# A change to a kernel

A Trainium2 kernel in Tile. Each change is traced through the code before it is run; then its result is given, and at the end why.

## The inputs

From the reference program:

~~~python
D_MODEL = 1024
BATCH = 1
SEQ = 1024
DEPTH = 1
HEAD_DIM = 64
SWA_HEADS = 8
SWA_KV_HEADS = 2
SWA_WINDOW = 128
DSA_HEADS = 8
DSA_KV_RANK = 128
IDX_HEADS = 8
IDX_DIM = 64
IDX_TOPK_MAX = 256
DSA_QBLOCK = 128
REL_BUCKETS = 32
REL_MAX_DIST = 128
N_SELF_HEADS = SWA_HEADS + DSA_HEADS
MEM_LEN = 256
MEM_HEADS = 4
MEM_HEAD_DIM = D_MODEL // MEM_HEADS
D_FF = 4 * D_MODEL
DN_ALPHA = (2.0 * DEPTH) ** 0.25
DN_BETA = (8.0 * DEPTH) ** -0.25
LN_EPS = 1e-5
NEG_INF = -1e30
IN_SPLITS = (SWA_HEADS * HEAD_DIM,
             SWA_KV_HEADS * HEAD_DIM,
             SWA_KV_HEADS * HEAD_DIM,
             DSA_HEADS * HEAD_DIM,
             DSA_KV_RANK,
             IDX_HEADS * IDX_DIM,
             IDX_DIM,
             IDX_HEADS)
D_IN = sum(IN_SPLITS)
MIX_WIDTH = (SWA_HEADS + DSA_HEADS) * HEAD_DIM
kernel_name = "hybrid_swa_sink_dsa_deepnorm_block"
~~~

The reference program's inputs, by name, type and shape:

~~~text
x: float32 [1, 1024, 1024]
mem: float32 [1, 256, 1024]
ln_emb_g: float32 [1024]
ln_emb_b: float32 [1024]
w_in: float32 [1, 1024, 1992]
b_in: float32 [1, 1992]
swa_sinks: float32 [1, 8]
dsa_kv_norm_g: float32 [1, 128]
dsa_w_uk: float32 [1, 8, 128, 64]
dsa_w_uv: float32 [1, 8, 128, 64]
idx_k_ln_g: float32 [1, 64]
idx_k_ln_b: float32 [1, 64]
rel_bias: float32 [32, 16]
w_o: float32 [1, 1024, 1024]
b_o: float32 [1, 1024]
ln1_g: float32 [1, 1024]
ln1_b: float32 [1, 1024]
xa_wq: float32 [1, 1024, 1024]
xa_bq: float32 [1, 1024]
xa_wkv: float32 [1, 1024, 2048]
xa_bkv: float32 [1, 2048]
xa_wo: float32 [1, 1024, 1024]
xa_bo: float32 [1, 1024]
ln2_g: float32 [1, 1024]
ln2_b: float32 [1, 1024]
w_up: float32 [1, 1024, 4096]
b_up: float32 [1, 4096]
w_down: float32 [1, 4096, 1024]
b_down: float32 [1, 1024]
ln3_g: float32 [1, 1024]
ln3_b: float32 [1, 1024]
~~~

## The kernel

This version passes the check below.

~~~python
import math
from contextlib import ExitStack
import concourse.bass as bass
import concourse.tile as tile
from concourse import mybir
from concourse._compat import with_exitstack
from concourse.masks import make_identity
F32 = mybir.dt.float32
F32R = mybir.dt.float32r
BF = mybir.dt.bfloat16
I32 = mybir.dt.int32
AF = mybir.ActivationFunctionType
OP = mybir.AluOpType
AX = mybir.AxisListType
T, D, M = 1024, 1024, 256
P = 128
KT = D // P
NB = T // P
H = 8
TOPK = 256
EPS = 1e-5
NEG = -1e30
ALPHA = 2.0 ** 0.25
BUCKETS = 32
@with_exitstack
def kernel_body(ctx: ExitStack, tc: tile.TileContext, x, mem, ln_emb_g, ln_emb_b, w_in, b_in,
                      swa_sinks, dsa_kv_norm_g, dsa_w_uk, dsa_w_uv, idx_k_ln_g, idx_k_ln_b, rel_bias,
                      w_o, b_o, ln1_g, ln1_b, xa_wq, xa_bq, xa_wkv, xa_bkv, xa_wo, xa_bo, ln2_g, ln2_b,
                      w_up, b_up, w_down, b_down, ln3_g, ln3_b, bucket_rows, out):
    nc = tc.nc
    PE, ACT, DVE, POOL, SP = nc.tensor, nc.scalar, nc.vector, nc.gpsimd, nc.sync
    x, mem, out = x[0], mem[0], out[0]
    w_in, w_o, xa_wq, xa_wkv, xa_wo, w_up, w_down = (w[0] for w in (w_in, w_o, xa_wq, xa_wkv, xa_wo, w_up, w_down))
    dsa_w_uk, dsa_w_uv = dsa_w_uk[0], dsa_w_uv[0]
    def pool(name, bufs=1, **kw):
        return ctx.enter_context(tc.tile_pool(name=name, bufs=bufs, **kw))
    def sub_pool(name, side=None):
        st = ExitStack()
        kw = {} if side is None else {"side": side}
        return st, st.enter_context(tc.tile_pool(name=name, bufs=1, reuse_waits="tile", **kw))
    pers = pool("pers")
    dram = pool("dram", space=bass.MemoryType.DRAM)
    def psum_pool(name):
        st = ExitStack()
        return st, st.enter_context(tc.tile_pool(name=name, bufs=1, space=bass.MemoryType.PSUM, reuse_waits="tile"))
    pst, psum = psum_pool("psa")
    def f(ap):
        return ap.bitcast(F32)
    def row_src(v, off, n, parts=P):
        return bass.AP(tensor=v.tensor, offset=v.offset + off, ap=[[0, parts], [1, n]])
    def rows(pl, v, off, n, tag="row", bufs=3):
        r = pl.tile([P, n], F32, name="row", tag=tag, bufs=bufs)
        SP.dma_start(r, row_src(v, off, n))
        return r
    def mm(o, a, b, start, stop):
        PE.matmul(o, a, b, start=start, stop=stop)
    def mm3(o, pairs, first=True, last=True):
        n = len(pairs)
        for i, (ah, al, bh, bl) in enumerate(pairs):
            mm(o, ah, bh, first and i == 0, False)
            mm(o, ah, bl, False, False)
            mm(o, al, bh, False, last and i == n - 1)
    ident = pers.tile([P, P], F32)
    make_identity(nc, ident)
    neg_half = pers.tile([P, 1], F32)
    DVE.memset(neg_half, -0.5)
    def rstd_of(pl, var, n=1, scale=1.0):
        r = pl.tile([P, n], F32, name="rstd", bufs=4)
        DVE.tensor_scalar(r, var, scale, EPS, op0=OP.mult, op1=OP.add)
        POOL.tensor_tensor(out=r, in0=r, in1=neg_half[:, 0:1].to_broadcast([P, n]), op=OP.pow)
        return r
    def norm_rows(pl, src, o, g, b, width):
        ch = (width + 511) // 512
        st = pl.tile([P, ch, 6], F32, name="bst", bufs=3)
        for c in range(ch):
            DVE.bn_stats(st[:, c], src[:, c * 512:min(width, c * 512 + 512)])
        mv = pl.tile([P, 2], F32, name="mv", bufs=3)
        DVE.bn_aggr(mv, st)
        r = rstd_of(pl, mv[:, 1:2])
        DVE.scalar_tensor_tensor(o, src, mv[:, 0:1], g, op0=OP.subtract, op1=OP.mult)
        DVE.scalar_tensor_tensor(o, o, r[:, 0:1], b, op0=OP.mult, op1=OP.add)
    pw = pool("pw", side="right")
    def wload(src, r0, nk, c0, nc_, pool_only=False):
        h = pw.tile([P, nk, nc_], F32R, name="wh", bufs=2)
        l = pw.tile([P, nk, nc_], F32R, name="wl", bufs=2)
        step = min(nk, 1024 // nc_)
        for k in range(0, nk, step):
            raw = pw.tile([P, step, nc_], F32, name="wr", bufs=2)
            r = r0 + k * P
            SP.dma_start(raw, src[r:r + step * P, c0:c0 + nc_].rearrange("(k p) c -> p k c", p=P))
            if pool_only:
                POOL.tensor_scalar(h[:, k:k + step], raw, 1.0, 1.0, op0=OP.mult, op1=OP.mult)
            else:
                ACT.activation(h[:, k:k + step], raw, AF.Copy)
            POOL.tensor_tensor(out=l[:, k:k + step], in0=raw, in1=f(h[:, k:k + step]), op=OP.subtract)
        return h, l
    NCOL = 77
    colst = pers.tile([P, NCOL], F32)
    sinkn = pers.tile([P, 8], F32)
    iwt = pers.tile([P, NB, 8], F32)
    ast, pa = sub_pool("pa")
    cT = pa.tile([P, 2, T], F32R)
    SCO = {}
    o0 = 0
    for n in range(2, NB):
        SCO[n] = o0
        o0 += (n + 1) * P
    xst, px = sub_pool("px")
    xT = px.tile([P, KT, 2, T], F32R)
    st0, p0 = sub_pool("p0")
    x0_d = dram.tile([NB, P, D], F32)
    kT_d = dram.tile([KT, P, M], F32)
    vwo_d = dram.tile([D, D], F32)
    va_d = dram.tile([NB, P, P], F32)
    ik_d = dram.tile([2, 64, T], F32)
    ka_d = dram.tile([2, 2, 64, T], F32)
    qa_d = dram.tile([H, 2, 64, T], F32)
    qb_d = dram.tile([H, 2, 64, T], F32)
    kb_d = dram.tile([H, 2, 64, T], F32)
    o_d = dram.tile([8, 2, P, T], F32)
    bias_d = dram.tile([2, 8, P, 384], F32)
    brow_d = dram.tile([2, 8, 384], F32)
    cr = p0.tile([NCOL, P], F32)
    for j0, v, off, n in ((0, b_in, 0, 5), (5, b_in, 768, 4), (9, b_in, 1408, 4), (13, xa_bq, 0, 8),
                          (21, xa_bkv, 0, 8), (29, b_up, 0, 32), (61, ln_emb_g, 0, 8), (69, ln_emb_b, 0, 8)):
        SP.dma_start(cr[j0:j0 + n], bass.AP(tensor=v.tensor, offset=v.offset + off, ap=[[P, n], [1, P]]))
    cv = p0.tile([8, P], F32)
    SP.dma_start(cv, bass.AP(tensor=xa_bkv.tensor, offset=xa_bkv.offset + D, ap=[[P, 8], [1, P]]))
    colv = pers.tile([P, 8], F32)
    def tables():
        pc = psum.tile([P, 512], F32, name="tr", bufs=3)
        PE.transpose(pc[:, :NCOL], cr, ident[:NCOL, :NCOL])
        PE.transpose(pc[:, 128:136], cv, ident[:8, :8])
        DVE.tensor_copy(colst, pc[:, :NCOL])
        DVE.tensor_copy(colv, pc[:, 128:136])
    C_QA, C_KA, C_QB, C_IQ, C_XQ, C_XK, C_UP, C_EG, C_EB = 0, 4, 5, 9, 13, 21, 29, 61, 69
    def bias_rows():
        tab = p0.tile([BUCKETS, 16], F32, name="tab")
        SP.dma_start(tab, rel_bias)
        oneh = p0.tile([BUCKETS, P + 1], F32, name="oneh")
        SP.dma_start(oneh, bucket_rows)
        SP.dma_start(sinkn, row_src(swa_sinks, 0, 8))
        DVE.tensor_scalar(sinkn, sinkn, -1.0, None, op0=OP.mult)
        for gidx in range(2):
            pb = psum.tile([P, 512], F32, name="mm", bufs=2)
            mm(pb[:8, :P + 1], tab[:, gidx * 8:gidx * 8 + 8], oneh, True, True)
            br = p0.tile([8, 384], F32, name="br", bufs=2)
            DVE.memset(br, NEG)
            if gidx == 0:
                DVE.tensor_copy(br[:, P:2 * P], pb[:8, :P])
            else:
                far = p0.tile([8, 1], F32, name="far")
                DVE.tensor_copy(far, pb[:8, P:P + 1])
                DVE.memset(br[:, 0:P], 0.0)
                DVE.tensor_scalar(br[:, P:2 * P], pb[:8, :P], far, None, op0=OP.subtract)
            SP.dma_start(brow_d[gidx], br)
            SP.dma_start(bias_d[gidx], bass.AP(tensor=brow_d.tensor, offset=brow_d[gidx].offset, ap=[[384, 8], [0, P], [1, 384]]))
    def bias_tile(pl, gidx, h, nh, bufs=2):
        bt = pl.tile([P, nh, 256], F32, name="bt%d" % gidx, bufs=bufs)
        s = bias_d[gidx, h]
        SP.dma_start(bt, bass.AP(tensor=s.tensor, offset=s.offset + 127, ap=[[383, P], [384 * P, nh], [1, 256]]))
        return bt
    xin = []
    def load_x(tb):
        xi = p0.tile([P, D], F32, name="xin", bufs=4)
        SP.dma_start(xi, x[tb * P:(tb + 1) * P])
        xin.append(xi)
    def norm_x(tb):
        st = p0.tile([P, 2, 6], F32, name="bst", bufs=3)
        for c in range(2):
            DVE.bn_stats(st[:, c], xin[tb][:, c * 512:c * 512 + 512])
        mv = p0.tile([P, 2], F32, name="mv", bufs=3)
        DVE.bn_aggr(mv, st)
        r = rstd_of(p0, mv[:, 1:2])
        nm = p0.tile([P, 1], F32, name="nm", bufs=3)
        DVE.tensor_scalar(nm, mv[:, 0:1], r[:, 0:1], -1.0, op0=OP.mult, op1=OP.mult)
        xn = p0.tile([P, D], F32, name="xn", bufs=6)
        ACT.activation(xn, xin[tb], AF.Identity, scale=r[:, 0:1], bias=nm[:, 0:1])
        SP.dma_start(x0_d[tb], xn)
        return xn
    for tb in range(6):
        load_x(tb)
    tables()
    TW = 328
    TC = ((0, 640, 128), (128, 1280, 128), (256, 1920, 72))
    traw = p0.tile([P, KT, TW], F32)
    btok = p0.tile([P, TW], F32)
    for d0, s0, n in TC:
        SP.dma_start(traw[:, :, d0:d0 + n], w_in[:, s0:s0 + n].rearrange("(k p) c -> p k c", p=P))
        SP.dma_start(btok[:, d0:d0 + n], row_src(b_in, s0, n))
    th = p0.tile([P, KT, TW], F32R)
    tl = p0.tile([P, KT, TW], F32R)
    for k in range(0, KT, 4):
        ACT.activation(th[:, k:k + 4], traw[:, k:k + 4], AF.Copy)
        POOL.tensor_tensor(out=tl[:, k:k + 4], in0=traw[:, k:k + 4], in1=f(th[:, k:k + 4]), op=OP.subtract)
    gk = rows(p0, dsa_kv_norm_g, 0, P, tag="row2")
    gi = rows(p0, idx_k_ln_g, 0, 64, tag="row2")
    bi = rows(p0, idx_k_ln_b, 0, 64, tag="row2")
    def tok_cols(tb):
        p = psum.tile([P, 512], F32, name="mm", bufs=2)
        mm3(p[:, :TW], [(xT[:, k, 0, tb * P:tb * P + P], xT[:, k, 1, tb * P:tb * P + P], th[:, k], tl[:, k])
                        for k in range(KT)])
        tk = p0.tile([P, TW], F32, name="tk", bufs=2)
        DVE.tensor_tensor(out=tk, in0=p[:, :TW], in1=btok, op=OP.add)
        SP.dma_start(va_d[tb], tk[:, 0:P])
        DVE.tensor_scalar(iwt[:, tb], tk[:, 320:328], 8.0 ** -0.5, None, op0=OP.mult)
        sq = p0.tile([P, P], F32, name="sq", bufs=2)
        ss = p0.tile([P, 1], F32, name="ss", bufs=2)
        ACT.activation(sq, tk[:, P:2 * P], AF.Square, accum_out=ss)
        r = rstd_of(p0, ss, 1, 1.0 / P)
        ci = p0.tile([P, P + 64], F32, name="ci", bufs=2)
        DVE.scalar_tensor_tensor(ci[:, 0:P], tk[:, P:2 * P], r[:, 0:1], gk, op0=OP.mult, op1=OP.mult)
        norm_rows(p0, tk[:, 256:320], ci[:, P:P + 64], gi, bi, 64)
        pt = psum.tile([P, 512], F32, name="lg", bufs=3)
        PE.transpose(pt[:, 0:P], ci[:, 0:P], ident)
        PE.transpose(pt[0:64, P:2 * P], ci[:, P:P + 64], ident)
        h = cT[:, 0, tb * P:tb * P + P]
        ACT.activation(h, pt[:, 0:P], AF.Copy)
        DVE.tensor_tensor(out=cT[:, 1, tb * P:tb * P + P], in0=pt[:, 0:P], in1=f(h), op=OP.subtract)
        ikt = p0.tile([64, 2, P], F32R, name="ikt", bufs=2)
        ACT.activation(ikt[:, 0], pt[0:64, P:2 * P], AF.Copy)
        DVE.tensor_tensor(out=ikt[:, 1], in0=pt[0:64, P:2 * P], in1=f(ikt[:, 0]), op=OP.subtract)
        SP.dma_start(ik_d[:, :, tb * P:tb * P + P].rearrange("l p t -> p l t"), f(ikt))
    def x_half(half, xns):
        for k in range(KT):
            p = psum.tile([P, 4, P], F32, name="tr", bufs=3)
            for i in range(4):
                PE.transpose(p[:, i], xns[i][:, k * P:(k + 1) * P], ident)
            t = p0.tile([P, 512], F32, name="xt", bufs=2)
            ACT.activation(t, p.rearrange("p i q -> p (i q)"), AF.Identity, scale=colst[:, C_EG + k:C_EG + k + 1],
                           bias=colst[:, C_EB + k:C_EB + k + 1])
            h = xT[:, k, 0, half * 512:half * 512 + 512]
            ACT.activation(h, t, AF.Copy)
            DVE.tensor_tensor(out=xT[:, k, 1, half * 512:half * 512 + 512], in0=t, in1=f(h), op=OP.subtract)
    for tb in (6, 7):
        load_x(tb)
    x_half(0, [norm_x(tb) for tb in range(4)])
    xns = [norm_x(tb) for tb in range(4, 8)]
    for tb in range(4):
        tok_cols(tb)
    x_half(1, xns)
    for tb in range(4, 8):
        tok_cols(tb)
    bias_rows()
    st0.close()
    HALVES = ((0, 512), (512, 512))
    pm = pool("pm", side="right", reuse_waits="tile")
    sst, psc = sub_pool("psc", "right")
    sc = psc.tile([P, o0], F32)
    fst, pf = sub_pool("pf")
    s1, p1 = sub_pool("p1", "right")
    def kdup(pl, src, tag, bufs):
        kk = pl.tile([P, 2, T], F32R, name="kk", tag=tag, bufs=bufs)
        for e in range(2):
            SP.dma_start(f(kk)[e * 64:e * 64 + 64], src.rearrange("l p t -> p l t"))
        return kk
    def load_q(pl, src, bufs):
        qs = pl.tile([P, T], F32R, name="qs", bufs=bufs)
        SP.dma_start(f(qs), src.rearrange("l p t -> (l p) t"))
        return qs
    def project(wh, wl, t0, n):
        p = psum.tile([P, 512], F32, name="mm", bufs=2)
        mm3(p[:, :n], [(wh[:, k], wl[:, k], xT[:, k, 0, t0:t0 + n], xT[:, k, 1, t0:t0 + n]) for k in range(KT)])
        return p[:, :n]
    def project_iq(w, j):
        cs = slice(j % 2 * P, j % 2 * P + P)
        bias = colst[:, C_IQ + j:C_IQ + j + 1]
        qs = [p1.tile([P, 768], F32R, name="qs", bufs=4) for _ in range(2)]
        for t0, n in ((256, 512), (768, 256)):
            p = project(w[0][:, :, cs], w[1][:, :, cs], t0, n)
            hl = pf.tile([P, 2, 512], F32R, name="hl", bufs=3)
            ACT.activation(hl[:, 0, :n], p, AF.Identity, bias=bias)
            DVE.scalar_tensor_tensor(hl[:, 1, :n], p, bias, f(hl[:, 0, :n]), op0=OP.add, op1=OP.subtract)
            for e in range(2):
                for r in range(2):
                    SP.dma_start(f(qs[e])[r * 64:r * 64 + 64, t0 - 256:t0 - 256 + n], f(hl)[e * 64:e * 64 + 64, r, :n])
        return qs
    def split_store(p, bias, scale, dst, t0, n):
        q = pf.tile([P, 512], F32, name="fo", bufs=2)
        ACT.activation(q[:, :n], p, AF.Identity, bias=bias, scale=scale)
        hl = pf.tile([P, 2, 512], F32R, name="hl", bufs=3)
        POOL.tensor_scalar(hl[:, 0, :n], q[:, :n], 1.0, 1.0, op0=OP.mult, op1=OP.mult)
        POOL.tensor_tensor(out=hl[:, 1, :n], in0=q[:, :n], in1=f(hl[:, 0, :n]), op=OP.subtract)
        for e in range(2):
            SP.dma_start(dst[e, :, :, t0:t0 + n].rearrange("l p t -> p l t"), f(hl)[e * 64:e * 64 + 64, :, :n])
    bka = pers.tile([P, 1], F32)
    DVE.tensor_scalar(bka, colst[:, C_KA:C_KA + 1], 0.125, None, op0=OP.mult)
    FW = {}
    def proj_unit(c0, nw, cs, bias, scale, dst, t0, n):
        if cs == 0 and t0 == 0:
            FW["p"] = wload(w_in, 0, KT, c0, nw, True)
        wh, wl = (x[:, :, cs:cs + P] for x in FW["p"])
        split_store(project(wh, wl, t0, n), bias, scale, dst, t0, n)
    fill = [(proj_unit, 512, P, 0, bka, 0.125, ka_d, t0, n) for t0, n in HALVES]
    for base, col, dst in ((0, C_QA, qa_d), (768, C_QB, qb_d)):
        for j in range(4):
            fill += [(proj_unit, base + j * P, 256, j % 2 * P, colst[:, col + j:col + j + 1], 1.0, dst[2 * j:2 * j + 2], t0, n)
                     for t0, n in HALVES]
    def latent_weights(pl, src, nm):
        raw = pf.tile([P, H, 64], F32, name="fo", bufs=2)
        SP.dma_start(raw, src.rearrange("h c d -> c h d"))
        h = pl.tile([P, H * 64], F32R, name=nm + "h")
        l = pl.tile([P, H * 64], F32R, name=nm + "l")
        ACT.activation(h, raw.rearrange("p h d -> p (h d)"), AF.Copy)
        POOL.tensor_tensor(out=l, in0=raw.rearrange("p h d -> p (h d)"), in1=f(h), op=OP.subtract)
        return h, l
    zcol = pers.tile([P, 1], F32)
    DVE.memset(zcol, 0.0)
    def lat(key, pl, src):
        FW[key] = latent_weights(pl, src, key)
    def latent_k(j, t0, n):
        ukh, ukl = FW["uk"]
        p = psum.tile([P, 512], F32, name="mm", bufs=2)
        mm3(p, [(ukh[:, j * P:j * P + P], ukl[:, j * P:j * P + P], cT[:, 0, t0:t0 + n], cT[:, 1, t0:t0 + n])])
        split_store(p, zcol, 0.125, kb_d[2 * j:2 * j + 2], t0, n)
    fill += [(lat, "uk", pf, dsa_w_uk), (lat, "uv", pa, dsa_w_uv)]
    fill += [(latent_k, j, t0, n) for j in range(4) for t0, n in HALVES]
    memT = [pm.tile([P, 4, 2, M], F32R, name="memT", tag="fb", bufs=2) for _ in range(2)]
    def mem_t(mt, g):
        mr = pf.tile([P, 512], F32, name="fo", bufs=2)
        SP.dma_start(mr, mem[mt * P:(mt + 1) * P, g * 512:g * 512 + 512])
        p = psum.tile([P, 4, P], F32, name="tr", bufs=3)
        for k in range(4):
            PE.transpose(p[:, k], mr[:, k * P:(k + 1) * P], ident)
        h = memT[g][:, :, 0, mt * P:mt * P + P]
        ACT.activation(h, p, AF.Copy)
        DVE.tensor_tensor(out=memT[g][:, :, 1, mt * P:mt * P + P], in0=p, in1=f(h), op=OP.subtract)
    def mem_proj(c):
        if c % 2 == 0:
            FW["w"] = wload(xa_wkv, 0, KT, c * P, 256)
        wh, wl = (x[:, :, c % 2 * P:c % 2 * P + P] for x in FW["w"])
        p = psum.tile([P, 512], F32, name="mm", bufs=2)
        mm3(p[:, :M], [(wh[:, k], wl[:, k], memT[k // 4][:, k % 4, 0], memT[k // 4][:, k % 4, 1]) for k in range(KT)])
        return p[:, :M]
    def mem_k(c):
        p = mem_proj(c)
        o = pf.tile([P, 512], F32, name="fo", bufs=2)
        ACT.activation(o[:, :M], p, AF.Identity, bias=colst[:, C_XK + c:C_XK + c + 1])
        SP.dma_start(kT_d[c], o[:, :M])
    def mem_v(h, d):
        if d == 0:
            FW["v"] = pf.tile([P, 2, 2, M], F32R, name="hl", bufs=3)
        vt = FW["v"]
        p = mem_proj(8 + 2 * h + d)
        bv = colv[:, 2 * h + d:2 * h + d + 1]
        ACT.activation(vt[:, d, 0], p, AF.Identity, bias=bv)
        DVE.scalar_tensor_tensor(vt[:, d, 1], p, bv, f(vt[:, d, 0]), op0=OP.add, op1=OP.subtract)
    def mem_vo(h, nh):
        vt = FW["v"]
        wh, wl = wload(xa_wo, h * 256, 2, nh * 512, 512)
        for mt in range(2):
            ms = slice(mt * P, mt * P + P)
            p = psum.tile([P, 512], F32, name="mm", bufs=2)
            mm3(p, [(vt[:, d, 0, ms], vt[:, d, 1, ms], wh[:, d], wl[:, d]) for d in range(2)])
            o = pf.tile([P, 512], F32, name="fo", bufs=2)
            ACT.activation(o, p, AF.Copy)
            SP.dma_start(vwo_d[h * 256 + mt * P:h * 256 + mt * P + P, nh * 512:nh * 512 + 512], o)
    fill += [(mem_t, mt, g) for mt in range(2) for g in range(2)] + [(mem_k, c) for c in range(KT)]
    for h in range(4):
        fill += [(mem_v, h, 0), (mem_v, h, 1), (mem_vo, h, 0), (mem_vo, h, 1)]
    fill.reverse()
    def fill_units(n):
        for _ in range(min(n, len(fill))):
            g, *a = fill.pop()
            g(*a)
    ik = kdup(p1, ik_d, "ik", 1)
    cm = p1.tile([P, P], F32, name="cm")
    DVE.memset(cm, 0.0)
    POOL.affine_select(out=cm, in_=cm, pattern=[[-1, P]], compare_op=OP.is_ge, fill=NEG, base=0, channel_multiplier=1)
    ring = [0]
    def index_scores(j, qs):
        for e in range(2):
            h = 2 * j + e
            for n in (2, 4, 6, 3, 5, 7):
                w = (n + 1) * P
                r = p1.tile([P, 1024], F32, name="r", bufs=3)
                for c0 in range(0, w, 512):
                    cw = min(512, w - c0)
                    ring[0] += 1
                    lg = psum.tile([P, 512], F32, name="lg", tag=("lg", "tr")[ring[0] % 2], bufs=3)
                    for hl in range(2):
                        mm(lg[:, :cw], qs[e][:, (n - 2) * P:(n - 1) * P], ik[:, hl, c0:c0 + cw], hl == 0, hl == 1)
                    ACT.activation(r[:, c0:c0 + cw], lg[:, :cw], AF.Relu, scale=0.125)
                s = sc[:, SCO[n]:SCO[n] + w]
                iw = iwt[:, n, h:h + 1]
                if h == 0:
                    DVE.tensor_scalar(s[:, :w - P], r[:, :w - P], iw, None, op0=OP.mult)
                    DVE.scalar_tensor_tensor(s[:, w - P:], r[:, w - P:w], iw, cm, op0=OP.mult, op1=OP.add)
                else:
                    DVE.scalar_tensor_tensor(s, r[:, :w], iw, s, op0=OP.mult, op1=OP.add)
    ahead = None
    for j in range(4):
        if j % 2 == 0:
            wq = wload(w_in, 0, KT, 1408 + j * P, 256)
        qs = project_iq(wq, j)
        if ahead is not None:
            index_scores(*ahead)
        ahead = (j, qs)
    index_scores(*ahead)
    SIGN = (NB - 2, NB - 1)
    thr = p1.tile([P, 6], I32)
    step = p1.tile([P, 6], I32)
    cnt0 = p1.tile([P, 6], F32)
    junk = {e: p1.tile([P, 1024], BF, name="junk" + e) for e in "va"}
    def srow(n):
        return sc[:, SCO[n]:SCO[n] + (n + 1) * P]
    def count(n, c, o):
        DVE.tensor_scalar(junk["v"][:, :(n + 1) * P], srow(n), f(c), None, op0=OP.is_ge, op1=OP.add, accum_out=o)
    class Chain:
        def __init__(self, blocks, sign):
            self.b, self.sign, k = blocks, sign, len(blocks)
            nm = str(blocks[0])
            self.t = p1.tile([P, k], I32, name="t" + nm)
            self.c = p1.tile([P, k], I32, name="c" + nm, bufs=2)
            self.u = p1.tile([P, k], I32, name="u" + nm, bufs=2)
            i0 = blocks[0] - 2
            if sign:
                DVE.tensor_scalar(self.t, thr[:, i0:i0 + k], -(1 << 31), None, op0=OP.bitwise_xor)
            else:
                DVE.tensor_copy(self.t, thr[:, i0:i0 + k])
            DVE.tensor_scalar(self.c, self.t, 1 << 30, None, op0=OP.bitwise_xor)
        def bit(self, b):
            k, nm = len(self.b), str(self.b[0])
            n = p1.tile([P, k], F32, name="n" + nm, bufs=2)
            for i, q in enumerate(self.b):
                if self.sign:
                    ACT.activation(junk["a"][:, :(q + 1) * P], srow(q), AF.Sign, bias=f(self.c[:, i:i + 1]),
                                   accum_out=n[:, i:i + 1])
                else:
                    count(q, self.c[:, i:i + 1], n[:, i:i + 1])
            least = 2 * TOPK - (self.b[0] + 1) * P if self.sign else TOPK
            u = p1.tile([P, k], I32, name="u" + nm, bufs=2)
            DVE.tensor_scalar(u, n, float(least), float(1 << b), op0=OP.is_ge, op1=OP.mult)
            if b:
                self.c = p1.tile([P, k], I32, name="c" + nm, bufs=2)
                DVE.scalar_tensor_tensor(self.c, self.t, 1 << (b - 1), u, op0=OP.bitwise_xor, op1=OP.bitwise_xor)
            DVE.tensor_tensor(out=self.t, in0=self.t, in1=u, op=OP.bitwise_xor)
    zero = p1.tile([P, 1], I32)
    DVE.memset(zero, 0)
    for n in range(2, NB):
        count(n, zero, cnt0[:, n - 2:n - 1])
    DVE.tensor_scalar(thr, cnt0, float(TOPK), -1.0, op0=OP.is_ge, op1=OP.add)
    DVE.tensor_scalar(step, thr, 2.0, 1.0, op0=OP.mult, op1=OP.add)
    chains = [Chain([n], True) for n in SIGN] + [Chain([n for n in range(2, NB) if n not in SIGN], False)]
    for b in range(30, -1, -1):
        for ch in chains:
            ch.bit(b)
        fill_units(2)
    for ch in chains:
        i0 = ch.b[0] - 2
        t2 = thr[:, i0:i0 + len(ch.b)]
        if not ch.sign:
            DVE.tensor_copy(t2, ch.t)
            continue
        lo, hi, c2 = (p1.tile([P, 1], I32, name=n + str(i0)) for n in ("lo", "hi", "cc"))
        DVE.tensor_scalar(t2, ch.t, -(1 << 31), None, op0=OP.bitwise_xor)
        DVE.tensor_scalar(lo, t2, 0xFFFF, None, op0=OP.bitwise_and)
        DVE.tensor_scalar(hi, t2, -0x10000, None, op0=OP.bitwise_and)
        DVE.tensor_tensor(out=lo, in0=lo, in1=step[:, i0:i0 + 1], op=OP.add)
        DVE.tensor_scalar(c2, lo, 0xFFFF, None, op0=OP.bitwise_and)
        DVE.tensor_tensor(out=lo, in0=lo, in1=c2, op=OP.subtract)
        DVE.tensor_tensor(out=hi, in0=hi, in1=lo, op=OP.add)
        DVE.tensor_tensor(out=c2, in0=c2, in1=hi, op=OP.bitwise_or)
        count(ch.b[0], c2, cnt0[:, i0:i0 + 1])
        DVE.tensor_scalar(lo, cnt0[:, i0:i0 + 1], float(TOPK), -1.0, op0=OP.is_ge, op1=OP.mult)
        DVE.tensor_tensor(out=c2, in0=c2, in1=t2, op=OP.bitwise_xor)
        DVE.tensor_tensor(out=c2, in0=c2, in1=lo, op=OP.bitwise_and)
        DVE.tensor_tensor(out=t2, in0=t2, in1=c2, op=OP.bitwise_xor)
    for n in range(2, NB):
        w = (n + 1) * P
        s = srow(n)
        t = f(thr[:, n - 2:n - 1])
        ngt = p1.tile([P, 2], F32, name="ngt", bufs=2)
        e = p1.tile([P, 1024], F32, name="r", bufs=3)
        pre = p1.tile([P, 1024], F32, name="r", bufs=3)
        DVE.tensor_scalar(junk["v"][:, :w], s, t, None, op0=OP.is_gt, op1=OP.add, accum_out=ngt[:, 0:1])
        DVE.tensor_scalar(ngt[:, 1:2], ngt[:, 0:1], -float(TOPK), None, op0=OP.add)
        DVE.tensor_scalar(e[:, :w], s, t, None, op0=OP.is_equal)
        DVE.tensor_tensor_scan(pre[:, :w], e[:, :w], e[:, :w], ngt[:, 1:2], OP.add, OP.bypass)
        DVE.scalar_tensor_tensor(e[:, :w], pre[:, :w], 0.0, e[:, :w], op0=OP.is_le, op1=OP.mult)
        DVE.scalar_tensor_tensor(e[:, :w], s, t, e[:, :w], op0=OP.is_gt, op1=OP.add)
        DVE.tensor_scalar(s, e[:, :w], -1.0, -NEG, op0=OP.add, op1=OP.mult)
    fill_units(len(fill))
    s1.close()
    fst.close()
    xst.close()
    srt, pq = sub_pool("pq", "right")
    s2, p2 = sub_pool("p2")
    mx = {}
    def mix_tile(half, k, pl, tag, bufs):
        t = pl.tile([P, 2, 2, 512], F32R, name="mx", tag=tag, bufs=bufs)
        raws = []
        for hl in range(2):
            raw = pw.tile([P, 2, 512], F32, name="wr", bufs=2)
            for e in range(2):
                SP.dma_start(raw[e * 64:e * 64 + 64], o_d[2 * k:2 * k + 2, e, hl * 64:hl * 64 + 64, half * 512:half * 512 + 512]
                             .rearrange("k p t -> p k t"))
            raws.append(raw)
        raw = raws[0]
        POOL.tensor_tensor(out=raw, in0=raw, in1=raws[1], op=OP.add)
        ACT.activation(t[:, :, 0], raw, AF.Copy)
        POOL.tensor_tensor(out=t[:, :, 1], in0=raw, in1=f(t[:, :, 0]), op=OP.subtract)
        mx[half, k] = t
    def split_probs(PT, pt):
        ACT.activation(PT[0], pt, AF.Copy)
        DVE.tensor_tensor(out=PT[1], in0=pt, in1=f(PT[0]), op=OP.subtract)
    VA = []
    for g in range(2):
        v = pm.tile([P, NB, P], F32R, name="VA", tag="fb", bufs=2)
        vraw = p2.tile([P, NB, 64], F32, name="VV", bufs=1)
        SP.dma_start(vraw, va_d[:, :, g * 64:g * 64 + 64].rearrange("n p d -> p n d"))
        ACT.activation(v[:, :, 0:64], vraw, AF.Copy)
        POOL.tensor_tensor(out=v[:, :, 64:P], in0=vraw, in1=f(v[:, :, 0:64]), op=OP.subtract)
        VA.append(v)
    def swa_unit(j, n2, KA, qs, bt):
        g = j // 2
        Lt = p2.tile([P, 2, 2, 260], F32, name="Lt", bufs=2)
        pe_ = p2.tile([P, 2, 2, 260], F32, name="pe_", bufs=4)
        sm = p2.tile([P, 3, 4], F32, name="sm", bufs=8)
        PT = p2.tile([P, 2, 2, 2, 2, P], F32R, name="PT", bufs=4)
        pv = psum.tile([P, 2, 2, P], F32, name="mm", bufs=2)
        for b in range(2):
            n = 2 * n2 + b
            lg = psum.tile([P, 2, 256], F32, name="lg", bufs=3)
            k0, s0 = (max(n - 1, 0) * P, 0 if n else P)
            w = 256 - s0
            for e in range(2):
                for hl in range(2):
                    mm(lg[:, e, s0:256], qs[e][:, n * P:n * P + P], KA[:, hl, k0:k0 + w], hl == 0, hl == 1)
            POOL.tensor_copy(Lt[:, b, :, 256], sinkn[:, 2 * j:2 * j + 2])
            for e in range(2):
                h = 2 * j + e
                i = 2 * b + e
                DVE.tensor_tensor_reduce(out=Lt[:, b, e, s0:256], in0=lg[:, e, s0:256], in1=bt[:, e, s0:], scale=-1.0,
                                         scalar=sinkn[:, h:h + 1], op0=OP.add, op1=OP.min, accum_out=sm[:, 0, i:i + 1])
                ACT.activation(pe_[:, b, e, s0:257], Lt[:, b, e, s0:257], AF.Exp, bias=sm[:, 0, i:i + 1], scale=-1.0,
                               accum_out=sm[:, 1, i:i + 1])
            DVE.reciprocal(sm[:, 2, 2 * b:2 * b + 2], sm[:, 1, 2 * b:2 * b + 2])
            for e in range(2):
                i = 2 * b + e
                POOL.tensor_scalar(pe_[:, b, e, s0:256], pe_[:, b, e, s0:256], sm[:, 2, i:i + 1], 1.0, op0=OP.mult, op1=OP.mult)
            sts = [1] if n == 0 else [0, 1]
            a = sts[0]
            pt = psum.tile([P, 2, 2, P], F32, name="tr", bufs=3)
            for s in sts:
                for e in range(2):
                    PE.transpose(pt[:, s, e], pe_[:, b, e, s * P:s * P + P], ident)
            split_probs((PT[:, 0, b, a:], PT[:, 1, b, a:]), pt[:, a:])
            for s in sts:
                for hl in range(2):
                    mm(pv[:, b], VA[g][:, n - 1 + s], PT[:, hl, b, s], s == a and hl == 0, s == 1 and hl == 1)
        o = p2.tile([P, 2, 256], F32, name="o", bufs=2)
        ACT.activation(o.rearrange("p e (b q) -> p b e q", b=2), pv, AF.Copy)
        SP.dma_start(o_d[j, :, :, n2 * 256:n2 * 256 + 256].rearrange("e p t -> p e t"), o)
    uvh, uvl = FW["uv"]
    def values(h0):
        vv = p2.tile([P, NB, 4, P], F32R, name="VV", bufs=1)
        us = slice(h0 * 64, h0 * 64 + 256)
        for s in range(0, NB, 2):
            p = psum.tile([P, 2, 256], F32, name="mm", bufs=2)
            for i in range(2):
                ts_ = slice((s + i) * P, (s + i) * P + P)
                mm3(p[:, i], [(cT[:, 0, ts_], cT[:, 1, ts_], uvh[:, us], uvl[:, us])])
            p_h = p.rearrange("p s (h d) -> p s h d", h=4)
            ACT.activation(vv[:, s:s + 2, :, 0:64], p_h, AF.Copy)
            DVE.tensor_tensor(out=vv[:, s:s + 2, :, 64:P], in0=p_h, in1=f(vv[:, s:s + 2, :, 0:64]), op=OP.subtract)
        return vv
    ident_r = p2.tile([P, P], F32R, name="ident_r")
    DVE.tensor_copy(ident_r, ident)
    none = p2.tile([P, 256], BF, name="none")
    DVE.memset(none, 0.0)
    def bias_parts(h):
        b = bias_tile(p2, 1, h, 1, 1)
        bb = p2.tile([P, 2, 256], F32R, name="bb", bufs=2)
        ACT.activation(bb[:, 0], b[:, 0], AF.Copy)
        POOL.tensor_tensor(out=bb[:, 1], in0=b[:, 0], in1=f(bb[:, 0]), op=OP.subtract)
        return bb
    def dsa_unit(h, n2, kk, qs, bb, VV):
        j, e = divmod(h, 2)
        ns = 2 * n2 + 2
        PT = [p2.tile([P, 2, 4, 2, P], F32R, name="PT", bufs=4) for _ in range((ns + 3) // 4)]
        for b in range(2):
            n = 2 * n2 + b
            w = (n + 1) * P
            wn = min(w, 256)
            Lt = p2.tile([P, 1040], F32, name="Lt", bufs=2)
            pe_ = p2.tile([P, 1040], F32, name="pe_", bufs=4)
            sm = p2.tile([P, 12], F32, name="sm", bufs=8)
            mask = srow(n) if n >= 2 else none[:, :w]
            for c0 in range(0, w, 512):
                cw = min(512, w - c0)
                ce = c0 + cw
                lg = psum.tile([P, 512], F32, name="lg", bufs=3)
                b0 = max(c0, w - wn)
                near = b0 < ce
                for hl in range(2):
                    mm(lg[:, :cw], qs[:, n * P:n * P + P], kk[:, hl, c0:ce], hl == 0, hl == 1 and not near)
                if near:
                    for hl in range(2):
                        mm(lg[:, b0 - c0:cw], ident_r, bb[:, hl, 256 - w + b0:256 - w + ce], False, hl == 1)
                DVE.tensor_tensor_reduce(out=Lt[:, c0:ce], in0=lg[:, :cw], in1=mask[:, c0:ce], scale=-1.0,
                                         scalar=sm[:, 0:1] if c0 else 3e38, op0=OP.add, op1=OP.min,
                                         accum_out=sm[:, 1:2] if ce == w else sm[:, 0:1])
            ACT.activation(pe_[:, :w], Lt[:, :w], AF.Exp, bias=sm[:, 1:2], scale=-1.0, accum_out=sm[:, 2:3])
            DVE.reciprocal(sm[:, 3:4], sm[:, 2:3])
            POOL.tensor_scalar(pe_[:, :w], pe_[:, :w], sm[:, 3:4], 1.0, op0=OP.mult, op1=OP.mult)
            for q in range((n + 4) // 4):
                m = min(4, n + 1 - 4 * q)
                pt = psum.tile([P, 4, P], F32, name="tr", bufs=3)
                for i in range(m):
                    PE.transpose(pt[:, i], pe_[:, (4 * q + i) * P:(4 * q + i + 1) * P], ident)
                split_probs((PT[q][:, 0, :m, b], PT[q][:, 1, :m, b]), pt[:, :m])
        pv = psum.tile([P, 2, P], F32, name="mm", bufs=2)
        for s in range(ns):
            for hl in range(2):
                q, i = divmod(s, 4)
                if s < ns - 1:
                    mm(pv, VV[:, s, h % 4], PT[q][:, hl, i], s == 0 and hl == 0, False)
                else:
                    mm(pv[:, 1], VV[:, s, h % 4], PT[q][:, hl, i, 1], False, hl == 1)
        o = p2.tile([P, 256], F32, name="od", bufs=2)
        DVE.tensor_copy(o, pv.rearrange("p b q -> p (b q)"))
        SP.dma_start(o_d[4 + j, e, :, n2 * 256:n2 * 256 + 256], o)
    for j in range(4):
        if j % 2 == 0:
            KA = kdup(pw, ka_d[j // 2], "wh", 2)
            VV = values(2 * j)
        qa = [load_q(pq, qa_d[2 * j + e], 8) for e in range(2)]
        bt = bias_tile(p2, 0, 2 * j, 2)
        dsa = []
        for h in (2 * j, 2 * j + 1):
            kk = kdup(pw, kb_d[h], "wl" if h % 2 else "wh", 2)
            dsa.append((h, kk, load_q(pq, qb_d[h], 8), bias_parts(h)))
        for n2 in range(NB // 2):
            swa_unit(j, n2, KA, qa, bt)
            for h, kk, qs, bb in dsa:
                dsa_unit(h, n2, kk, qs, bb, VV)
    w_ready = [wload(w_o, kc * 512, 4, 0, 512) for kc in range(2)]
    for k in range(2):
        mix_tile(0, k, pm, "fb", 2)
    s2.close()
    srt.close()
    sst.close()
    ast.close()
    pst.close()
    pst, psum = psum_pool("psd")
    pr = pool("pr", reuse_waits="tile")
    pact = pool("pact", reuse_waits="tile")
    s3, p3 = sub_pool("p3")
    xr = [pr.tile([P, D], F32, name=f"xr{i}") for i in range(NB)]
    def vec(v):
        return rows(pr, v, 0, D)
    NA = 10
    def act_tiles(n=4):
        return [pact.tile([P, 2, 2, 512], F32R, name="aT", bufs=NA) for _ in range(n)]
    def proj_tok(act, src, half, ready=(), between=None):
        ready = list(ready)
        for nh in range(2):
            ps = [psum.tile([P, 512], F32, name="mm", bufs=6) for _ in range(4)]
            for kc in range(2):
                wh, wl = ready.pop(0) if ready else wload(src, kc * 512, 4, nh * 512, 512)
                for i in range(4):
                    mm3(ps[i], [(act[kc * 2 + k // 2][:, k % 2, 0, i * P:i * P + P],
                                 act[kc * 2 + k // 2][:, k % 2, 1, i * P:i * P + P], wh[:, k], wl[:, k]) for k in range(4)],
                        kc == 0, kc == 1)
            for i in range(4):
                xs = xr[half * 4 + i][:, nh * 512:nh * 512 + 512]
                DVE.tensor_tensor(out=xs, in0=ps[i], in1=xs, op=OP.add)
            if nh == 0 and between is not None:
                between()
    def ln_half(half, g, b, dst):
        for i in range(4):
            tb = half * 4 + i
            t = pr.tile([P, D], F32, name="lt", bufs=2)
            norm_rows(pr, xr[tb], t, g, b, D)
            POOL.tensor_scalar(xr[tb], t, ALPHA, 1.0, op0=OP.mult, op1=OP.mult)
            for q in range(KT // 4):
                p = psum.tile([P, 2, 2, P], F32, name="tr", bufs=2)
                for k in range(4):
                    PE.transpose(p[:, k // 2, k % 2], t[:, (q * 4 + k) * P:(q * 4 + k + 1) * P], ident)
                for k in range(2):
                    h = dst[q * 2 + k][:, :, 0, i * P:i * P + P]
                    ACT.activation(h, p[:, k], AF.Copy)
                    DVE.tensor_tensor(out=dst[q * 2 + k][:, :, 1, i * P:i * P + P], in0=p[:, k], in1=f(h), op=OP.subtract)
    mix_tile(0, 2, pact, "aT", NA)
    mix_tile(0, 3, pact, "aT", NA)
    x1T = []
    for half in range(2):
        if half == 0:
            ag, ab, bo = vec(ln_emb_g), vec(ln_emb_b), rows(pr, b_o, 0, D, tag="lt", bufs=2)
            DVE.tensor_scalar(ag, ag, ALPHA, None, op0=OP.mult)
            DVE.scalar_tensor_tensor(ab, ab, ALPHA, bo, op0=OP.mult, op1=OP.add)
        for tb in range(half * 4, half * 4 + 4):
            SP.dma_start(xr[tb], x0_d[tb])
            DVE.tensor_tensor(out=xr[tb], in0=xr[tb], in1=ag, op=OP.mult)
            DVE.tensor_tensor(out=xr[tb], in0=xr[tb], in1=ab, op=OP.add)
        def next_mix():
            for k in range(4):
                mix_tile(1, k, pact, "aT", NA)
        proj_tok([mx[half, k] for k in range(4)], w_o, half, *((w_ready, next_mix) if half == 0 else ()))
        if half == 0:
            g1, b1 = vec(ln1_g), vec(ln1_b)
        x1T.append(act_tiles())
        ln_half(half, g1, b1, x1T[half])
    x2T = []
    for half in range(2):
        pT = [pm.tile([P, 2, 2, 512], F32R, name="pT", tag="fb", bufs=2) for _ in range(2)] + act_tiles(2)
        for h in range(4):
            wh, wl = wload(xa_wq, 0, KT, h * 256, 256)
            qT = p3.tile([P, 2, 2, 512], F32R, name="qT", bufs=1)
            for d in range(2):
                p = psum.tile([P, 512], F32, name="mm", bufs=6)
                mm3(p, [(wh[:, k, d * P:d * P + P], wl[:, k, d * P:d * P + P], x1T[half][k // 2][:, k % 2, 0],
                         x1T[half][k // 2][:, k % 2, 1]) for k in range(KT)])
                bq = colst[:, C_XQ + 2 * h + d:C_XQ + 2 * h + d + 1]
                ACT.activation(qT[:, d, 0], p, AF.Identity, bias=bq)
                DVE.scalar_tensor_tensor(qT[:, d, 1], p, bq, f(qT[:, d, 0]), op0=OP.add, op1=OP.subtract)
            raw = p3.tile([P, 2, 256], F32, name="kr", bufs=1)
            SP.dma_start(raw, kT_d[2 * h:2 * h + 2].rearrange("d p m -> p d m"))
            kh = p3.tile([P, 2, 256], F32R, name="kh")
            kl = p3.tile([P, 2, 256], F32R, name="kl")
            ACT.activation(kh, raw, AF.Copy)
            POOL.tensor_tensor(out=kl, in0=raw, in1=f(kh), op=OP.subtract)
            for t2 in range(2):
                sp = psum.tile([P, 2, 256], F32, name="mm", bufs=6)
                for i in range(2):
                    tk = slice((2 * t2 + i) * P, (2 * t2 + i + 1) * P)
                    mm3(sp[:, i], [(qT[:, d, 0, tk], qT[:, d, 1, tk], kh[:, d], kl[:, d]) for d in range(2)])
                sm = p3.tile([P, 3, 2], F32, name="sm3", bufs=3)
                DVE.tensor_reduce(out=sm[:, 0], in_=sp, op=OP.max, axis=AX.X)
                DVE.tensor_scalar(sm[:, 0], sm[:, 0], -0.0625, None, op0=OP.mult)
                pe_ = p3.tile([P, 2, 256], F32, name="pec", bufs=2)
                for i in range(2):
                    ACT.activation(pe_[:, i], sp[:, i], AF.Exp, bias=sm[:, 0, i:i + 1], scale=0.0625, accum_out=sm[:, 1, i:i + 1])
                DVE.reciprocal(sm[:, 2], sm[:, 1])
                for i in range(2):
                    POOL.tensor_scalar(pe_[:, i], pe_[:, i], sm[:, 2, i:i + 1], 1.0, op0=OP.mult, op1=OP.mult)
                pt = psum.tile([P, 2, 2, P], F32, name="tr", bufs=2)
                for m in range(2):
                    for i in range(2):
                        PE.transpose(pt[:, m, i], pe_[:, i, m * P:m * P + P], ident)
                ts_ = slice(t2 * 256, t2 * 256 + 256)
                hs = pT[h][:, :, 0, ts_]
                pt2 = pt.rearrange("p m i q -> p m (i q)")
                ACT.activation(hs, pt2, AF.Copy)
                DVE.tensor_tensor(out=pT[h][:, :, 1, ts_], in0=pt2, in1=f(hs), op=OP.subtract)
        if half == 0:
            bxo, g2, b2 = vec(xa_bo), vec(ln2_g), vec(ln2_b)
        for i in range(4):
            POOL.tensor_tensor(out=xr[half * 4 + i], in0=xr[half * 4 + i], in1=bxo, op=OP.add)
        proj_tok(pT, vwo_d, half)
        x2T.append(act_tiles())
        ln_half(half, g2, b2, x2T[half])
    s3.close()
    s4, p4 = sub_pool("p4")
    bdn = vec(b_down)
    for tb in range(NB):
        POOL.tensor_tensor(out=xr[tb], in0=xr[tb], in1=bdn, op=OP.add)
    g3, b3 = vec(ln3_g), vec(ln3_b)
    NFC = 8
    for c in range(NFC):
        ff = []
        for d in range(4):
            pl, tag, bufs = ((pact, "aT", NA), (pm, "fb", 2), (p4, "fc", 2))[(c * 4 + d) % 6 // 2]
            ff.append(pl.tile([P, 2, T], F32R, name="ff", tag=tag, bufs=bufs))
        ws = [wload(w_up, 0, KT, c * 512 + c2 * 256, 256) for c2 in range(2)]
        order = [(d, half) for half in range(2) for d in range(4)] if c == 0 else [(d, half) for d in range(4) for half in range(2)]
        for d, half in order:
            wh, wl = ws[d // 2]
            ds = slice(d % 2 * P, d % 2 * P + P)
            col = C_UP + c * 4 + d
            hs = slice(half * 512, half * 512 + 512)
            p = psum.tile([P, 512], F32, name="mm", bufs=6)
            mm3(p, [(wh[:, k, ds], wl[:, k, ds], x2T[half][k // 2][:, k % 2, 0], x2T[half][k // 2][:, k % 2, 1])
                    for k in range(KT)])
            r = pr.tile([P, 2, 512], F32, name="lt", bufs=2)
            ACT.activation(r[:, 0], p, AF.Relu, bias=colst[:, col:col + 1])
            DVE.tensor_tensor(out=r[:, 1], in0=r[:, 0], in1=r[:, 0], op=OP.mult)
            ACT.activation(ff[d][:, 0, hs], r[:, 1], AF.Copy)
            DVE.tensor_tensor(out=ff[d][:, 1, hs], in0=r[:, 1], in1=f(ff[d][:, 0, hs]), op=OP.subtract)
        dw = [wload(w_down, c * 512, 4, nh * 512, 512) for nh in range(2)]
        order = [(nh, tb) for nh in range(2) for tb in range(NB)] if c < NFC - 1 else \
            [(nh, tb) for tb in range(NB) for nh in range(2)]
        for nh, tb in order:
            wh, wl = dw[nh]
            p = psum.tile([P, 512], F32, name="mm", bufs=6)
            mm3(p, [(ff[k][:, 0, tb * P:tb * P + P], ff[k][:, 1, tb * P:tb * P + P], wh[:, k], wl[:, k]) for k in range(4)])
            xs = xr[tb][:, nh * 512:nh * 512 + 512]
            DVE.tensor_tensor(out=xs, in0=p, in1=xs, op=OP.add)
            if c == NFC - 1 and nh == 1:
                t = pr.tile([P, D], F32, name="lt", bufs=2)
                norm_rows(pr, xr[tb], t, g3, b3, D)
                SP.dma_start(out[tb * P:(tb + 1) * P], t)
    s4.close()
    pst.close()
_INS = ['x', 'mem', 'ln_emb_g', 'ln_emb_b', 'w_in', 'b_in', 'swa_sinks', 'dsa_kv_norm_g', 'dsa_w_uk', 'dsa_w_uv',
        'idx_k_ln_g', 'idx_k_ln_b', 'rel_bias', 'w_o', 'b_o', 'ln1_g', 'ln1_b', 'xa_wq', 'xa_bq', 'xa_wkv', 'xa_bkv',
        'xa_wo', 'xa_bo', 'ln2_g', 'ln2_b', 'w_up', 'b_up', 'w_down', 'b_down', 'ln3_g', 'ln3_b']
_OUTS = [((1, 1024, 1024), 'float32')]
def _bucket_rows():
    import numpy as np
    n = np.concatenate([np.arange(P)[::-1], [P]])
    nf = np.maximum(n, 1).astype(np.float32)
    ex = BUCKETS // 2
    big = ex + (np.log(nf / np.float32(ex)) / np.float32(math.log(128 / ex)) * (BUCKETS - ex)).astype(np.int32)
    b = np.where(n < ex, n, np.minimum(big, BUCKETS - 1))
    return (np.arange(BUCKETS)[:, None] == b[None]).astype(np.float32)
def _build(nc, arrays, inputs, **kw):
    import numpy as _np
    args = []
    named = [(n, inputs[n]) for n in _INS] + [("bucket_rows", _bucket_rows())]
    for name, v in named:
        a = _np.ascontiguousarray(v)
        arrays[f"in_{name}_dram"] = a
        args.append(nc.dram_tensor(f"in_{name}_dram", a.shape, mybir.dt.from_np(a.dtype), kind="ExternalInput").ap())
    for i, (shape, dtype) in enumerate(_OUTS):
        args.append(nc.dram_tensor(f"out_{i}_dram", shape, mybir.dt.from_np(_np.dtype(dtype)), kind="ExternalOutput").ap())
    with tile.TileContext(nc, schedule_with_timeline_sim=True) as tc:
        kernel_body(tc, *args, **kw)
def kernel(**inputs):
    import concourse.bacc as _bacc
    from concourse.bass_utils import run_bass_kernel_spmd as _run
    nc = _bacc.Bacc("TRN2", target_bir_lowering=False, num_devices=1)
    arrays = {}
    _build(nc, arrays, inputs)
    r = _run(nc, [arrays], core_ids=[0])
    return r.results[0]["out_0_dram"]
~~~

## The check

Each version is built for the chip and then run in the instruction-level simulator with its race detector on. The run must end, and the outputs must be finite and agree with the reference within bounds. A version can fail by a data race, a semaphore race, a deadlock, NaN or inf, wrong values, a read of memory that it has not written, or a refusal by the build. The simulator fills memory that was never written with NaN and refuses most reads of bytes that still belong to an earlier tile. Tile gives a tile its slot at its first write; tiles of one tag take their slots in the order in which the code first writes them, while other ready work may be reordered; a deadlock over slots is found when the kernel is built.

## Change 1, to the kernel above

~~~diff
--- before.py
+++ after.py
@@ -487,20 +487,21 @@
     srt, pq = sub_pool("pq", "right")
     s2, p2 = sub_pool("p2")
     mx = {}
-    def mix_tile(half, k, pl, tag, bufs):
+    def mix_tile(half, k, pl, tag, bufs, rpl, rtag, rbufs, eng):
         t = pl.tile([P, 2, 2, 512], F32R, name="mx", tag=tag, bufs=bufs)
-        raws = []
+        raw = rpl.tile([P, 2, 2, 512], F32, name="mxr", tag=rtag, bufs=rbufs)
         for hl in range(2):
-            raw = pw.tile([P, 2, 512], F32, name="wr", bufs=2)
             for e in range(2):
-                SP.dma_start(raw[e * 64:e * 64 + 64], o_d[2 * k:2 * k + 2, e, hl * 64:hl * 64 + 64, half * 512:half * 512 + 512]
-                             .rearrange("k p t -> p k t"))
-            raws.append(raw)
-        raw = raws[0]
-        POOL.tensor_tensor(out=raw, in0=raw, in1=raws[1], op=OP.add)
-        ACT.activation(t[:, :, 0], raw, AF.Copy)
-        POOL.tensor_tensor(out=t[:, :, 1], in0=raw, in1=f(t[:, :, 0]), op=OP.subtract)
+                SP.dma_start(raw[e * 64:e * 64 + 64, hl],
+                             o_d[2 * k:2 * k + 2, e, hl * 64:hl * 64 + 64, half * 512:half * 512 + 512].rearrange("k p t -> p k t"))
+        eng.tensor_tensor(out=raw[:, 0], in0=raw[:, 0], in1=raw[:, 1], op=OP.add)
+        ACT.activation(t[:, :, 0], raw[:, 0], AF.Copy)
+        eng.tensor_tensor(out=t[:, :, 1], in0=raw[:, 0], in1=f(t[:, :, 0]), op=OP.subtract)
         mx[half, k] = t
+    neg_one = p2.tile([P, 1], F32, name="neg_one")
+    DVE.memset(neg_one, -1.0)
+    def recip(o, v, n):
+        POOL.tensor_tensor(out=o, in0=v, in1=neg_one[:, 0:1].to_broadcast([P, n]), op=OP.pow)
     def split_probs(PT, pt):
         ACT.activation(PT[0], pt, AF.Copy)
         DVE.tensor_tensor(out=PT[1], in0=pt, in1=f(PT[0]), op=OP.subtract)
@@ -535,7 +536,7 @@
                                          scalar=sinkn[:, h:h + 1], op0=OP.add, op1=OP.min, accum_out=sm[:, 0, i:i + 1])
                 ACT.activation(pe_[:, b, e, s0:257], Lt[:, b, e, s0:257], AF.Exp, bias=sm[:, 0, i:i + 1], scale=-1.0,
                                accum_out=sm[:, 1, i:i + 1])
-            DVE.reciprocal(sm[:, 2, 2 * b:2 * b + 2], sm[:, 1, 2 * b:2 * b + 2])
+            recip(sm[:, 2, 2 * b:2 * b + 2], sm[:, 1, 2 * b:2 * b + 2], 2)
             for e in range(2):
                 i = 2 * b + e
                 POOL.tensor_scalar(pe_[:, b, e, s0:256], pe_[:, b, e, s0:256], sm[:, 2, i:i + 1], 1.0, op0=OP.mult, op1=OP.mult)
@@ -602,7 +603,7 @@
                                          scalar=sm[:, 0:1] if c0 else 3e38, op0=OP.add, op1=OP.min,
                                          accum_out=sm[:, 1:2] if ce == w else sm[:, 0:1])
             ACT.activation(pe_[:, :w], Lt[:, :w], AF.Exp, bias=sm[:, 1:2], scale=-1.0, accum_out=sm[:, 2:3])
-            DVE.reciprocal(sm[:, 3:4], sm[:, 2:3])
+            recip(sm[:, 3:4], sm[:, 2:3], 1)
             POOL.tensor_scalar(pe_[:, :w], pe_[:, :w], sm[:, 3:4], 1.0, op0=OP.mult, op1=OP.mult)
             for q in range((n + 4) // 4):
                 m = min(4, n + 1 - 4 * q)
@@ -635,9 +636,9 @@
             swa_unit(j, n2, KA, qa, bt)
             for h, kk, qs, bb in dsa:
                 dsa_unit(h, n2, kk, qs, bb, VV)
+    for k in range(2):
+        mix_tile(0, k, pm, "fb", 2, pw, "wl", 2, POOL)
     w_ready = [wload(w_o, kc * 512, 4, 0, 512) for kc in range(2)]
-    for k in range(2):
-        mix_tile(0, k, pm, "fb", 2)
     s2.close()
     srt.close()
     sst.close()
@@ -682,8 +683,8 @@
                     h = dst[q * 2 + k][:, :, 0, i * P:i * P + P]
                     ACT.activation(h, p[:, k], AF.Copy)
                     DVE.tensor_tensor(out=dst[q * 2 + k][:, :, 1, i * P:i * P + P], in0=p[:, k], in1=f(h), op=OP.subtract)
-    mix_tile(0, 2, pact, "aT", NA)
-    mix_tile(0, 3, pact, "aT", NA)
+    for k in (2, 3):
+        mix_tile(0, k, pact, "aT", NA, p3, "qT", 1, DVE)
     x1T = []
     for half in range(2):
         if half == 0:
@@ -696,7 +697,7 @@
             DVE.tensor_tensor(out=xr[tb], in0=xr[tb], in1=ab, op=OP.add)
         def next_mix():
             for k in range(4):
-                mix_tile(1, k, pact, "aT", NA)
+                mix_tile(1, k, pact, "aT", NA, p3, "qT", 1, DVE)
         proj_tok([mx[half, k] for k in range(4)], w_o, half, *((w_ready, next_mix) if half == 0 else ()))
         if half == 0:
             g1, b1 = vec(ln1_g), vec(ln1_b)
~~~

### Trace

**Step 1. Hunks in order.**
- Hunk 1: `mix_tile` gains `rpl, rtag, rbufs, eng`. Two `wr` raws become one `raw` [P,2,2,512] F32 in a given pool and tag; the add and subtract go to `eng`. A new `neg_one` [P,1] is made in `p2`, and `recip` is POOL `pow` with exponent -1.
- Hunk 2: `swa_unit` takes `recip(..., 2)` on `sm[:, 2, 2b:2b+2]`.
- Hunk 3: `dsa_unit` takes `recip(..., 1)` on `sm[:, 3:4]`.
- Hunk 4: the two `mix_tile(0, k)` calls move before `w_ready`; their raw goes to `pw` tag `wl`, on POOL.
- Hunk 5: mixes (0,2) and (0,3) put their raw in `p3` tag `qT`, bufs 1, on DVE.
- Hunk 6: `next_mix` does the same for half 1.

**Step 2. Are all bytes of `raw` written before the add?** The DMAs write `raw[e * 64:e * 64 + 64, hl]` for hl in 0,1 and e in 0,1. Each destination is [64,2,512], and the source `o_d[2k:2k+2, e, hl*64:hl*64+64, half*512:...]`, rearranged "k p t -> p k t", is also [64,2,512]. The first trip (0,0) fills partitions 0-63 of plane 0 and the last (1,1) partitions 64-127 of plane 1. Four quarters cover 128 partitions by 2 planes, so the add reads nothing unwritten.

Plane 0 holds rows 0-63 of `o_d` and plane 1 rows 64-127, exactly the two former raws. The sum in `raw[:, 0]` is [P,2,512], like `t[:, :, 0]` and `t[:, :, 1]`. For k=3, half=1 the source is `o_d[6:8]`, columns 512-1023, inside [8,2,P,T]. The values are unchanged.

**Step 3. Does a partition step stray into a later dim?** The destination keeps partitions in dim 0, with the later dims inside the row, so the SBUF rule on partitions holds.

**Step 4. `recip` operands.** `POOL.tensor_tensor(out=o, in0=v, in1=neg_one[:, 0:1].to_broadcast([P, n]), op=OP.pow)` has the form of `rstd_of`, with a different exponent and width. All operands are SBUF: `sm` and `neg_one` come from `p2`. The Trainium skill states that GpSimd cannot reach PSUM; no PSUM tile is named here.

With n=2, `sm[:, 1, 2b:2b+2]` is [P,2]: at b=0 indices 0,1 and at b=1 indices 2,3. Both were written by the Exp `accum_out` for e=0,1 with `i = 2*b+e`. With n=1, `sm[:, 2:3]` comes from the Exp before it. `neg_one` is set by `DVE.memset(neg_one, -1.0)` before the first unit.

Can the base be zero or negative? It is a sum of exponentials around a row extreme. In `dsa_unit` the largest term is exp(0)=1. In `swa_unit` the minimum starts from `sinkn` and the sink column is included, so a term of 1 exists there too. The power is finite and equals the reciprocal to fp32 accuracy.

**Step 5. Pool after Pool.** `recip` writes `sm` and the next POOL instruction reads it as a pointer scalar. The skill warns of stale reads when a different Q7 core wrote the partitions. Here each core owns the same 16 partitions in both instructions, start partition 0. Tile also sees the overlap on `sm[:, 2, ...]` as a dependency. In `swa_unit`, the e=0 and e=1 scalings touch different columns of `pe_`. No unordered access remains.

**Step 6. Space in the `p2` phase, with `neg_one` added.** Bytes per partition:
- `pw`: 16384 + 16384 + 8192 = 40960.
- `pa`: `cT` 8192 plus uv h and l 4096 = 12288.
- `pm`: 16384. `psc`: 33*128*4 = 16896. `pq`: 8*4096 = 32768.
- `p2`: VV 16384, Lt 8320, pe_ 16640, sm 8*64 = 512, PT 32768, o 4096, ident_r 512, none 512, bt1 1024, bt0 4096, bb 4096, od 2048; total 91008.
- `pers`, padded to 32: 512+32+320+32+256+32+32+32 = 1248.

The sum is 211552, and `neg_one` makes it 211584. The skill gives about 208 KiB usable, which leaves about 1,200. The margin is thin. With the 32-byte pad per partition it fits.

**Step 7. Tag `wl`.** The raw takes 2*2*512*4 = 8192 bytes. `wl` from `wload` is 8*256*4 = 8192, and `kdup`'s `kk` is 2*1024*4 = 8192. The slot does not grow. The last `wl` holders are the `kk` of h=5 and h=7.

Raw 0 and raw 1 follow h=5 and h=7 in written order, and both of those are released after their last `dsa_unit`. Then `w_ready` needs two `wl` slots. Could it wait on a mix that waits on it? Mix k needs a `wl` slot, the `fb` slot of `VA[k]` (released by `swa_unit`), POOL and ACT. None of these depends on `w_ready`. The code writes mix first and `w_ready` second, and each raw dies at its subtract, so the chain is acyclic. The `wr` slots now serve `wload` alone.

**Step 8. Tag `qT` in `p3`.** Here too the raw is 8192 bytes, and `qT` [P,2,2,512] F32R is 8192 with bufs 1. `s3, p3 = sub_pool("p3")` precedes the first use, and `s3.close()` comes after the last. Six raws pass through one slot: (0,2), (0,3), then (1,0) to (1,3), then the query `qT`. Each is released by its own subtract.

Does that subtract need something later? It needs an `aT` slot: two for (0,2), (0,3), then four more, 6 of 10. `x1T[0]` brings it to 10 only after `next_mix`. `x1T[1]` reuses the slots of half 0's mixes, free after `proj_tok`. No circular wait.

The `p3` bytes may have belonged to `pq` or `psc`; `reuse_waits="tile"` orders the first DMA after those tiles, whose last users do not wait on `p3`.

**Step 9. DVE as `eng`.** The add and subtract have two SBUF inputs, both starting at partition 0, so the same-quadrant condition holds. The F32R output `t[:, :, 1]` from DVE resembles `xT`'s low part. The add in place is elementwise, with out and in0 on identical addresses, and `tensor_tensor` has no two-port mode, so no overlap hazard arises. ACT's copy waits for the add and the subtract for the copy, by Tile's tracking on `raw` and `t`.

**Step 10. Moved read of `o_d`.** `mix_tile(0, 0..1)` reads `o_d[0:4]`, written by `SP.dma_start(o_d[j, ...])` in units that all precede the moved call. The DRAM tile is tracked, so the loads follow those stores.

**Step 11. Weighing.** No fault was found. The riskiest new access is the raw in the single `qT` slot, closed by its own `eng.tensor_tensor(out=t[:, :, 1], ...)`, which releases it without any later work. The residual doubts are the margin of about 1,200 bytes of step 6 and the rounding of `pow`. The forecast is that the version passes.

Verdict before the run: it passes the check (chance of passing: 86 in 100).

### Result

The version passed the check.

## Why change 1 passed

A near version deadlocked:

~~~text
DeadlockException: Deadlock detected!
Tile mxr_7042 (needed by I-7043, InstDMACopy from kernel.py::495) is waiting for a slot of tag 'wl' of pool 'pw' (bufs=2); all of that tag's slots are held by wl_7022, wl_7032.
Tile kr_8225 (needed by I-8226, InstDMACopy from kernel.py::720) is waiting for a slot of tag 'kr' (without tag= or offset=, a tile's tag is its name) of pool 'p3' (bufs=1); all of that tag's slots are held by kr_8096.
Tile wh_7266 (needed by I-7270, InstActivation from kernel.py::94) is waiting for a slot of tag 'wh' (without tag= or offset=, a tile's tag is its name) of pool 'pw' (bufs=2); all of that tag's slots are held by wh_7021, wh_7031.
[cut]
~~~

From that version to this one:

~~~diff
--- before.py
+++ after.py
@@ -637,7 +637,7 @@
             for h, kk, qs, bb in dsa:
                 dsa_unit(h, n2, kk, qs, bb, VV)
-    w_ready = [wload(w_o, kc * 512, 4, 0, 512) for kc in range(2)]
     for k in range(2):
         mix_tile(0, k, pm, "fb", 2, pw, "wl", 2, POOL)
+    w_ready = [wload(w_o, kc * 512, 4, 0, 512) for kc in range(2)]
     s2.close()
     srt.close()
~~~

The weakest place is the raw tile of `mix_tile(0, k, pm, "fb", 2, pw, "wl", 2, POOL)`, which shares the two `wl` slots with `wload`. Here it is written before `w_ready = [wload(w_o, kc * 512, 4, 0, 512) for kc in range(2)]`. Each raw therefore follows the `kk` tiles of h=5 and h=7 and is freed by its own subtract; the weights take the slots afterwards.

The near version has the two statements the other way round. Both `wl` slots then go to `w_ready`, which the message shows: mxr_7042 waits for `wl`, held by wl_7022 and wl_7032. Those two are released only after the `proj_tok` matmuls. The kc=0 matmuls read `mx[0, 0]` and `mx[0, 1]`, and these cannot be made without the raws. That closes the cycle. wh_7266 waits on wh_7021 and wh_7031, held by the same unfinished matmuls; the `kr` line is likely further backlog.

The deciding rule is in the text of the check, and the holders that the message names agree with it: tiles of one tag get slots in written order. The original kernel also wrote `w_ready` first, but was protected because its raws used tag `wr`, whose two slots no pending weight holds. The near deadlock is found at build, so nothing reaches a chip.

The trace in hindsight. The forecast was right. Step 7 decided it: it asked whether `w_ready` and the mixes could wait on each other and closed it by the written order and the release at the subtract.

One step is false. Step 8: "`x1T[1]` reuses the slots of half 0's mixes". Only (0,2) and (0,3) hold `aT` slots, as (0,0) and (0,1) are in `fb`; the four tiles need two more, freed by half 1's mixes after `proj_tok` of half 1. The conclusion stands.

Step 6 recounts to 211584 with about 1,200 left; the pass settles the fit and, in the simulator, the `pow` rounding. Accuracy of `pow` on a chip: not run.

To carry over. When a temporary moves onto a tag that prefetched weights also use, check that no earlier-written holder of all its slots waits for a consumer of the temporary's result; statement order decides who gets the slots.
